# Hybrid layer: gated state-space and forget-gate attention branches, merged, projected and normalised

A Trainium2 kernel in Tile, and a series of changes to it. Each change is traced through the code, then its result is given.

The kernel normalises and transposes `x` into a high and low part, `hh` and `hl`, and every projection except that in `dt_and_f`, which packs both weight parts into one operand and takes two, is three TensorE matmuls per 128-row slice on operands split the same way. The state-space branch walks four groups of eight chunks in `ssd`, and the attention branch walks eight head pairs in `att_heads`; `_interleave` mixes other projections into the code order of both. ScalarE and VectorE evacuate PSUM, GpSimd does masks and some elementwise work, and early gates and the merged state-space result pass through the DRAM tiles `th_dram` and `ms_dram`. Tile derives every semaphore from the accesses in code order and gives a slot to a new tile after all accessors of the old one. `const`, `big`, `wp` and `gp` stay open throughout while `pro`, `ssm`, `bra`, `att`, `brb` and `fin` open one after another; of the about 208 KiB per partition that the Trainium skill's SBUF page calls usable, the pools share 207.84375 KiB.

## The inputs

The reference program's inputs, by name, type and shape:

~~~text
x: float32 [1, 1024, 1024]
pre_norm_g: float32 [1, 1024]
w_in: float32 [1, 1024, 9248]
conv_w: float32 [1, 4, 2048]
conv_b: float32 [1, 2048]
dt_bias: float32 [1, 16]
a_log: float32 [1, 16]
d_skip: float32 [1, 16]
ssm_norm_g: float32 [1, 1024]
fgate_b: float32 [1, 16]
w_branch_ssm: float32 [1, 1024, 1024]
w_branch_att: float32 [1, 1024, 1024]
w_out: float32 [1, 1024, 1024]
post_norm_g: float32 [1, 1024]
~~~

## The kernel

This version passes the check below.

~~~python
import itertools
from contextlib import ExitStack
import concourse.bass as bass
from concourse import mybir
from concourse._compat import with_exitstack
from concourse.masks import make_identity
F32 = mybir.dt.float32
F32R = mybir.dt.float32r
BF16 = mybir.dt.bfloat16
AF = mybir.ActivationFunctionType
ALU = mybir.AluOpType
AX = mybir.AxisListType
PSUM = bass.MemoryType.PSUM
P = 128
T = 1024
D = 1024
NK = D // P
NT = T // P
HALF = 512
NG = 4
HEADS = 16
EPS = 1e-6
NEG = -1.0e30
EARLY_S = 4
EARLY_A = 8
OFF_Z, OFF_X, OFF_DT = 0, 1024, 3072
OFF_B, OFF_C = 2048, 2560
OFF_Q, OFF_K, OFF_V, OFF_F = 3088, 4112, 5136, 6160
OFF_ZA, OFF_GS, OFF_GA = 6176, 7200, 8224
def _unit_columns():
    cols = {}
    for i in range(8):
        cols["z", i] = OFF_Z + P * i
        cols["x", i] = OFF_X + P * i
        cols["q", i] = OFF_Q + P * i
        cols["k", i] = OFF_K + P * i
        cols["za", i] = OFF_ZA + P * i
        cols["gs", i] = OFF_GS + P * i
        cols["ga", i] = OFF_GA + P * i
    for g in range(NG):
        cols["b", g] = OFF_B + P * g
        cols["c", g] = OFF_C + P * g
    return cols
_COLS = _unit_columns()
_UNIT = {key: i for i, key in enumerate(_COLS)}
def _interleave(main, main_cost, fill, fill_cost):
    done = [0.0, 0.0]
    gens = [main, fill]
    cost = [main_cost, max(fill_cost, 1e-9)]
    live = [True, True]
    while any(live):
        w = 0 if done[0] / cost[0] <= done[1] / cost[1] else 1
        if not live[w]:
            w = 1 - w
        try:
            done[w] += next(gens[w])
        except StopIteration:
            live[w] = False
            done[w] = 1e9
def _chain(*gens):
    for g in gens:
        yield from g
def _run(gen):
    for _ in gen:
        pass
@with_exitstack
def hybrid_layer(ctx: ExitStack, tc, a, out, dbg=None):
    nc = tc.nc
    dbg = dbg or {}
    const = ctx.enter_context(tc.tile_pool(name="const", bufs=1))
    big = ctx.enter_context(tc.tile_pool(name="big", bufs=1))
    pmm = ctx.enter_context(tc.tile_pool(name="pmm", bufs=2, space=PSUM))
    wp = ctx.enter_context(tc.tile_pool(name="wp", bufs=2))
    gp = ctx.enter_context(tc.tile_pool(name="gp", bufs=2))
    ident = const.tile([P, P], F32, name="ident")
    make_identity(nc, ident)
    onesr = const.tile([P, P], F32R, name="onesr")
    ones = onesr.bitcast(F32)
    nc.vector.memset(ones, 1.0)
    tri = const.tile([P, P], F32, name="tri")
    nc.gpsimd.affine_select(tri, ones, [[1, P]], ALU.is_ge, 0.0, base=0, channel_multiplier=-1)
    stri = const.tile([P, P], F32, name="stri")
    nc.gpsimd.affine_select(stri, ones, [[-1, P]], ALU.is_gt, 0.0, base=0, channel_multiplier=1)
    strir = const.tile([P, P], F32R, name="strir")
    nc.vector.tensor_copy(strir, stri)
    cst = const.tile([P, 128], F32, name="cst")
    nc.scalar.dma_start(cst, a["cst"])
    cw = cst[:, 0:64].rearrange("p (i j) -> p i j", j=4)
    cb = cst[:, 64:80]
    preg = cst[:, 80:88]
    ng = cst[:, 88:96]
    dsk = cst[:, 96:104]
    alog = cst[:, 104:120]
    bdf = cst[0:32, 120:121]
    epst = const.tile([P, 1], F32, name="epst")
    nc.vector.memset(epst, EPS)
    warm = const.tile([P, 1], F32, name="warm")
    nc.scalar.activation(warm, epst, AF.Sqrt)
    eps4 = const.tile([P, 1], F32, name="eps4")
    nc.vector.memset(eps4, 4.0 * EPS)
    nc.vector.tensor_scalar(cst[:, 0:80], cst[:, 0:80], 0.5, None, ALU.mult)
    f_dram = tc.dram_tile([HEADS, 2, T], F32, name="f_dram")
    ms_dram = tc.dram_tile([NK, P, T], F32, name="ms_dram")
    th_dram = tc.dram_tile([EARLY_S + EARLY_A, P, T], F32, name="th_dram")
    def load_split(src, shape):
        raw = wp.tile(shape, F32, tag="raw", name="raw")
        nc.sync.dma_start(raw, src)
        wh = wp.tile(shape, F32R, tag="wh", bufs=3, name="wh")
        nc.scalar.activation(wh, raw, AF.Copy)
        wl = wp.tile(shape, F32R, tag="wl", bufs=3, name="wl")
        nc.vector.tensor_tensor(wl, raw, wh, ALU.subtract)
        return wh, wl
    hh = big.tile([P, NK, T], F32R, tag="bigh", name="hh")
    hl = big.tile([P, NK, T], F32R, tag="bigl", name="hl")
    hhs = [hh[:, k, :] for k in range(NK)]
    hls = [hl[:, k, :] for k in range(NK)]
    def half(ch):
        return slice(ch * HALF, (ch + 1) * HALF)
    def product(src, xh, xl, evac, order=(0, 1), tiles={}):
        wh, wl = load_split(src, [P, NK, P])
        for ch in order:
            sl = half(ch)
            if ch in tiles:
                ps = tiles[ch]()
            else:
                ps = pmm.tile([P, HALF], F32, tag="mm", name="ps_in")
            for k in range(NK):
                nc.tensor.matmul(ps, wh[:, k, :], xh[k][:, sl], start=(k == 0), stop=False)
                nc.tensor.matmul(ps, wh[:, k, :], xl[k][:, sl], start=False, stop=False)
                nc.tensor.matmul(ps, wl[:, k, :], xh[k][:, sl], start=False, stop=(k == NK - 1))
            evac(ch, sl, ps)
            yield 5.2
    def project(key, evac, order=(0, 1), tiles={}):
        return product(a["wu"][_UNIT[key]], hhs, hls, evac, order, tiles)
    def early_gate(key, i):
        def evac(ch, sl, ps):
            th = gp.tile([P, HALF], F32, tag="th", name="th")
            nc.scalar.activation(th, ps, AF.Tanh, scale=0.5)
            nc.gpsimd.dma_start(th_dram[i, :, sl], th)
        return project(key, evac)
    def split_and_gate(src, pool, name, base, early):
        yh = [pool.tile([P, T], F32R, name=f"yh{i}") for i in range(NK)]
        yl = [pool.tile([P, T], F32R, name=f"yl{i}") for i in range(NK)]
        def split(i):
            nc.scalar.activation(yh[i], src[:, i, :], AF.Copy)
            nc.vector.tensor_tensor(yl[i], src[:, i, :], yh[i], ALU.subtract)
        for i in range(early, NK):
            split(i)
            def evac(ch, sl, ps, i=i):
                nc.scalar.activation(src[:, i, sl], ps, AF.Tanh, scale=0.5)
            _run(project((name, i), evac))
        for i in range(early):
            split(i)
            nc.gpsimd.dma_start(src[:, i, :], th_dram[base + i])
        return yh, yl
    def gate(ps):
        th = gp.tile([P, HALF], F32, tag="th", name="th")
        nc.scalar.activation(th, ps, AF.Tanh, scale=0.5)
        nc.vector.scalar_tensor_tensor(th, th, 1.0, ps, ALU.add, ALU.mult)
        return th
    dtn = const.tile([P, NT, 32], F32, name="dtn")
    da = const.tile([P, NT, HEADS], F32, name="da")
    dah = const.tile([P, NT, HEADS], F32R, name="dah")
    dal = const.tile([P, NT, HEADS], F32R, name="dal")
    tend = const.tile([P, NT, HEADS], F32, name="tend")
    cdec = const.tile([P, NT, HEADS], F32, name="cdec")
    with tc.tile_pool(name="pro", bufs=1, reuse_waits="tile") as pro, tc.tile_pool(
        name="prop", bufs=4, space=PSUM, reuse_waits="tile"
    ) as prop:
        ss = pro.tile([P, NT], F32, name="ss")
        rstd = pro.tile([P, NT], F32, name="rstd")
        for hf in range(2):
            xs_ = []
            for j in range(4):
                t = hf * 4 + j
                xt = pro.tile([P, D], F32, tag="xt", bufs=8, name="xt")
                nc.sync.dma_start(xt, a["x"][t * P : (t + 1) * P, :])
                sqt = pro.tile([P, D], F32, tag="sqt", bufs=1, name="sqt")
                nc.scalar.activation(sqt, xt, AF.Square, accum_out=ss[:, t : t + 1])
                nc.scalar.activation(rstd[:, t : t + 1], ss[:, t : t + 1], AF.Sqrt, bias=epst, scale=1.0 / D)
                nc.vector.reciprocal(rstd[:, t : t + 1], rstd[:, t : t + 1])
                nc.vector.tensor_scalar(xt, xt, rstd[:, t : t + 1], None, ALU.mult)
                xs_.append(xt)
            sl = half(hf)
            for k in range(NK):
                pt = prop.tile([P, HALF], F32, tag="pt", name="pt")
                for j in range(4):
                    nc.tensor.transpose(pt[:, j * P : (j + 1) * P], xs_[j][:, k * P : (k + 1) * P], ident)
                g = preg[:, k : k + 1]
                if k % 4 == 3:
                    nc.vector.tensor_scalar(hh[:, k, sl], pt, g, None, ALU.mult)
                else:
                    nc.scalar.activation(hh[:, k, sl], pt, AF.Copy, scale=g)
                nc.vector.scalar_tensor_tensor(
                    hl[:, k, sl], pt, g, hh[:, k, sl], ALU.mult, ALU.subtract
                )
    def dt_and_f(pp):
        scr = big.tile([P, NK, T], F32, tag="m", name="scr")
        dft = scr[0:32, 0, :]
        fc = scr[0:HEADS, 1, :]
        fr = scr[0:HEADS, 2:4, :]
        wdf = scr[:, 4, 0:256].rearrange("p (k c) -> p k c", k=NK)
        lo = scr[0:32, 4, 512:1024]
        u, zz, z2 = (scr[:, 5, 256 * n : 256 * n + 256].rearrange("p (c h) -> p c h", c=NT) for n in range(3))
        w_ea = scr[:, 6, 0 : 256 + HEADS]
        w = w_ea[:, 0:256].rearrange("p (c h) -> p c h", c=NT)
        ea = w_ea[:, 256:]
        nc.sync.dma_start(wdf, a["wdf"])
        nc.vector.tensor_scalar(ea, alog, -1.0, None, ALU.mult)
        dl = wp.tile([P, NK, P], F32R, tag="wh", bufs=3, name="dl")
        nc.vector.memset(dl[:, :, 64:128].bitcast(F32), 0.0)
        nc.vector.tensor_copy(dl[:, :, 0:32], wdf)
        nc.vector.tensor_tensor(dl[:, :, 32:64], wdf, dl[:, :, 0:32], ALU.subtract)
        for ch in range(2):
            sl = half(ch)
            ps = pmm.tile([P, HALF], F32, tag="mm", name="ps_df")
            for k in range(NK):
                nc.tensor.matmul(ps, dl[:, k, :], hh[:, k, sl], start=(k == 0), stop=False)
                nc.tensor.matmul(ps, dl[:, k, :], hl[:, k, sl], start=False, stop=(k == NK - 1))
            nc.scalar.activation(lo, ps[32:64, :], AF.Identity, bias=bdf)
            nc.vector.tensor_tensor(dft[:, sl], ps[0:32, :], lo, ALU.add)
        pt = pp.tile([P, HALF], F32, tag="tr", bufs=2, name="pt_df")
        for c in range(NT):
            nc.tensor.transpose(pt[:, c * 32 : (c + 1) * 32], dft[:, c * P : (c + 1) * P], ident[0:32, 0:32])
        nc.vector.tensor_copy(u, pt[:, 0 : NT * 32].rearrange("p (c h) -> p c h", c=NT))
        nc.vector.scalar_tensor_tensor(w, u, -1.0, u, ALU.mult, ALU.max)
        nc.scalar.activation(w_ea, w_ea, AF.Exp, scale=-1.0)
        nc.vector.tensor_scalar(zz, w, 2.0, None, ALU.add)
        nc.vector.reciprocal(zz, zz)
        nc.vector.tensor_tensor(zz, zz, w, ALU.mult)
        nc.vector.tensor_tensor(z2, zz, zz, ALU.mult)
        nc.vector.tensor_scalar(w, z2, 1.0 / 17.0, 1.0 / 15.0, ALU.mult, ALU.add)
        for n in (13, 11, 9, 7, 5, 3, 1):
            nc.vector.tensor_tensor(w, w, z2, ALU.mult)
            nc.vector.tensor_scalar(w, w, 1.0 / n, None, ALU.add)
        nc.vector.tensor_tensor(w, w, zz, ALU.mult)
        nc.vector.tensor_scalar(z2[:, :, 0:16], u[:, :, 0:16], 0.0, None, ALU.max)
        nc.vector.tensor_scalar(z2[:, :, 16:32], u[:, :, 16:32], 0.0, None, ALU.min)
        nc.vector.scalar_tensor_tensor(
            dtn[:, :, 0:16], w[:, :, 0:16], 2.0, z2[:, :, 0:16], ALU.mult, ALU.add
        )
        nc.vector.scalar_tensor_tensor(
            dtn[:, :, 16:32], w[:, :, 16:32], -2.0, z2[:, :, 16:32], ALU.mult, ALU.add
        )
        nc.vector.scalar_tensor_tensor(
            da, dtn[:, :, 0:16], -1.0, ea.unsqueeze(1).to_broadcast([P, NT, HEADS]), ALU.mult, ALU.mult
        )
        nc.vector.tensor_copy(dah, da)
        nc.vector.tensor_tensor(dal, da, dah, ALU.subtract)
        pe_ = pp.tile([P, HALF], F32, tag="tr", bufs=2, name="pt_te")
        nc.tensor.matmul(pe_[:, 0:P], stri, da.rearrange("p c h -> p (c h)"), start=True, stop=True)
        nc.tensor.matmul(pe_[:, P : 2 * P], ones, da.rearrange("p c h -> p (c h)"), start=True, stop=True)
        nc.scalar.activation(tend, pe_[:, 0:P].rearrange("p (c h) -> p c h", c=NT), AF.Exp)
        nc.scalar.activation(cdec, pe_[:, P : 2 * P].rearrange("p (c h) -> p c h", c=NT), AF.Exp)
        for ch in range(2):
            pf = pp.tile([P, HALF], F32, tag="tr", bufs=2, name="pt_f")
            for j in range(4):
                c = ch * 4 + j
                nc.tensor.matmul(
                    pf[0:HEADS, j * P : (j + 1) * P], dtn[:, c, 16:32], tri, start=True, stop=True
                )
            for j in range(4):
                c = ch * 4 + j
                if c == 0:
                    nc.vector.tensor_copy(fc[:, 0:P], pf[0:HEADS, 0:P])
                else:
                    nc.vector.tensor_scalar(
                        fc[:, c * P : (c + 1) * P], pf[0:HEADS, j * P : (j + 1) * P],
                        fc[:, c * P - 1 : c * P], None, ALU.add,
                    )
        nc.vector.tensor_scalar(fr[:, 0, :].bitcast(F32R), fc, -1.0, None, ALU.mult)
        nc.vector.scalar_tensor_tensor(
            fr[:, 1, :].bitcast(F32R), fc, -1.0, fr[:, 0, :], ALU.mult, ALU.subtract
        )
        nc.sync.dma_start(f_dram, fr)
        if "dtn" in dbg:
            nc.sync.dma_start(dbg["dtn"], dtn)
            nc.sync.dma_start(dbg["fc"], fc)
    with tc.tile_pool(name="ssm", bufs=1, reuse_waits="tile") as sp, tc.tile_pool(
        name="ssmp", bufs=1, space=PSUM, reuse_waits="tile"
    ) as pp:
        def conv_unit(key, tile_idx, dst):
            before = [None]
            def evac(ch, sl, ps):
                up = sp.tile([P, HALF + 4], F32, tag="u", bufs=2, name="up")
                if ch == 0:
                    nc.vector.memset(up[:, 0:3], 0.0)
                else:
                    nc.vector.tensor_copy(up[:, 0:3], before[0][:, HALF : HALF + 3])
                before[0] = up
                nc.scalar.activation(up[:, 3 : HALF + 3], ps, AF.Copy)
                d = dst[:, sl]
                nc.vector.tensor_scalar(
                    d, up[:, 3 : HALF + 3], cw[:, tile_idx, 3:4], cb[:, tile_idx : tile_idx + 1], ALU.mult, ALU.add
                )
                for j in (2, 1, 0):
                    nc.vector.scalar_tensor_tensor(
                        d, up[:, j : j + HALF], cw[:, tile_idx, j : j + 1], d, ALU.mult, ALU.add
                    )
                th = gp.tile([P, HALF], F32, tag="th", name="th")
                nc.scalar.activation(th, d, AF.Tanh)
                nc.vector.scalar_tensor_tensor(d, th, 1.0, d, ALU.add, ALU.mult)
            return project(key, evac)
        groups = {}
        def xbc(g):
            xs = [sp.tile([P, T], F32, tag="xs", bufs=4, name=f"xs{j}") for j in range(2)]
            bt = sp.tile([P, T], F32, tag="bt", bufs=2, name="bt")
            ct = sp.tile([P, T], F32, tag="ct", bufs=2, name="ct")
            groups[g] = (xs, bt, ct)
            yield from conv_unit(("b", g), 8 + g, bt)
            yield from conv_unit(("c", g), 12 + g, ct)
            for j in range(2):
                yield from conv_unit(("x", 2 * g + j), 2 * g + j, xs[j])
        def ssd(g):
            xs, bt, ct = groups[g]
            hs = slice(4 * g, 4 * g + 4)
            prev = None
            yps = None
            for c in range(NT):
                cs = slice(c * P, (c + 1) * P)
                rh = sp.tile([P, 4, P], F32R, tag="rh", bufs=2, name="rh")
                rl = sp.tile([P, 4, P], F32R, tag="rl", bufs=2, name="rl")
                tri4 = tri.unsqueeze(1).to_broadcast([P, 4, P])
                nc.gpsimd.tensor_tensor(rh, tri4, dah[:, c, hs].unsqueeze(2).to_broadcast([P, 4, P]), ALU.mult)
                nc.gpsimd.tensor_tensor(rl, tri4, dal[:, c, hs].unsqueeze(2).to_broadcast([P, 4, P]), ALU.mult)
                tr = pp.tile([P, HALF], F32, tag="tr", bufs=2, name="tr")
                nc.tensor.transpose(tr[:, 0:P], xs[0][:, cs], ident)
                nc.tensor.transpose(tr[:, P : 2 * P], xs[1][:, cs], ident)
                xdt = sp.tile([P, 4, 64], F32, tag="xdt", bufs=2, name="xdt")
                nc.vector.tensor_tensor(
                    xdt, tr[:, 0 : 2 * P].rearrange("p (h d) -> p h d", h=4),
                    dtn[:, c, hs].unsqueeze(2).to_broadcast([P, 4, 64]), ALU.mult,
                )
                nc.tensor.matmul(tr[:, 3 * P :], bt[:, cs], ct[:, cs], start=True, stop=True)
                cbm = sp.tile([P, P], F32, tag="cbm", bufs=2, name="cbm")
                nc.vector.tensor_tensor(cbm, tr[:, 3 * P :], tri, ALU.mult)
                seg = pp.tile([P, 4, P], F32, tag="sg", bufs=2, name="seg")
                nc.tensor.matmul(seg, strir, rh, start=True, stop=False)
                nc.tensor.matmul(seg, strir, rl, start=False, stop=True)
                m4 = sp.tile([P, 4, P], F32, tag="m4", bufs=2, name="m4")
                nc.scalar.activation(m4, seg, AF.Exp)
                nc.vector.tensor_tensor(m4, m4, cbm.unsqueeze(1).to_broadcast([P, 4, P]), ALU.mult)
                if c > 0:
                    eps_ = pp.tile([P, 4, P], F32, tag="sg", bufs=2, name="eps_")
                    nc.tensor.matmul(eps_, onesr, rh, start=True, stop=False)
                    nc.tensor.matmul(eps_, onesr, rl, start=False, stop=True)
                    ce = sp.tile([P, 4, P], F32, tag="ce", bufs=2, name="ce")
                    nc.scalar.activation(ce, eps_, AF.Exp)
                    nc.gpsimd.tensor_tensor(ce, ce, ct[:, cs].unsqueeze(1).to_broadcast([P, 4, P]), ALU.mult)
                if c < NT - 1:
                    nc.tensor.transpose(tr[:, 2 * P : 3 * P], bt[:, cs], ident)
                    bn = sp.tile([P, P], F32, tag="bn", bufs=2, name="bn")
                    nc.scalar.activation(bn, tr[:, 2 * P : 3 * P], AF.Copy)
                    xe = sp.tile([P, 4, 64], F32, tag="xe", bufs=2, name="xe")
                    nc.gpsimd.tensor_tensor(
                        xe, xdt, tend[:, c, hs].unsqueeze(2).to_broadcast([P, 4, 64]), ALU.mult
                    )
                    st = pp.tile([P, 4, 64], F32, tag="st", bufs=1, name="st")
                    nc.tensor.matmul(st, bn, xe, start=True, stop=True)
                    new = sp.tile([P, 4, 64], F32, tag="prev", bufs=3, name="new")
                    if c == 0:
                        nc.vector.tensor_copy(new, st)
                    else:
                        nc.gpsimd.tensor_tensor(
                            new, prev, cdec[:, c, hs].unsqueeze(2).to_broadcast([P, 4, 64]), ALU.mult
                        )
                        nc.vector.tensor_tensor(new, new, st, ALU.add)
                if c % 2 == 0:
                    yps = pp.tile([P, 2, 2 * P], F32, tag="y", bufs=1, name="yps")
                cc = slice((c % 2) * P, (c % 2 + 1) * P)
                for j in range(2):
                    for e in range(2):
                        h = 2 * j + e
                        nc.tensor.matmul(
                            yps[e * 64 : e * 64 + 64, j, cc], xdt[:, h, :], m4[:, h, :], start=True, stop=(c == 0)
                        )
                    if c > 0:
                        for e in range(2):
                            h = 2 * j + e
                            nc.tensor.matmul(
                                yps[e * 64 : e * 64 + 64, j, cc], prev[:, h, :], ce[:, h, :], start=False, stop=True
                            )
                if c < NT - 1:
                    prev = new
                if c % 2 == 1:
                    c2 = slice((c - 1) * P, (c + 1) * P)
                    for j in range(2):
                        i = 2 * g + j
                        nc.vector.scalar_tensor_tensor(
                            xs[j][:, c2], xs[j][:, c2], dsk[:, i : i + 1], yps[:, j, :], ALU.mult, ALU.add
                        )
                yield 3.5
        def z_gate(g):
            xs = groups[g][0]
            for j in range(2):
                def evac(ch, sl, ps, j=j):
                    th = gate(ps)
                    nc.vector.tensor_tensor(xs[j][:, sl], xs[j][:, sl], th, ALU.mult)
                yield from project(("z", 2 * g + j), evac)
        def ssm_norm(g):
            xs = groups[g][0]
            for ch in range(2):
                sl = half(ch)
                s0 = sp.tile([P, HALF], F32, tag="s0", name="s0")
                s1 = sp.tile([P, HALF], F32, tag="s1", name="s1")
                nc.scalar.activation(s0, xs[0][:, sl], AF.Square)
                nc.scalar.activation(s1, xs[1][:, sl], AF.Square)
                nc.gpsimd.tensor_tensor(s0, s0, s1, ALU.add)
                sq = [sp.tile([P, HALF], F32R, name=f"sq{j}") for j in range(2)]
                nc.scalar.activation(sq[0], s0, AF.Copy)
                nc.gpsimd.tensor_tensor(sq[1], s0, sq[0], ALU.subtract)
                pv = pp.tile([P, HALF], F32, tag="tr", bufs=2, name="pv")
                for j in range(2):
                    nc.tensor.matmul(pv, onesr, sq[j], start=(j == 0), stop=(j == 1))
                nc.scalar.activation(s1, pv, AF.Sqrt, bias=eps4, scale=1.0 / 256.0)
                nc.vector.reciprocal(s1, s1)
                for j in range(2):
                    i = 2 * g + j
                    nc.vector.scalar_tensor_tensor(
                        ys[:, i, sl], xs[j][:, sl], ng[:, i : i + 1], s1, ALU.mult, ALU.mult
                    )
                yield 1.0
        dt_and_f(pp)
        ys = big.tile([P, NK, T], F32, tag="m", name="ys")
        _run(xbc(0))
        for g in range(NG):
            fill, cost = [], 0.0
            if g > 0:
                fill += [z_gate(g - 1), ssm_norm(g - 1)]
                cost += 22.8
            if g < NG - 1:
                fill.append(xbc(g + 1))
                cost += 41.6
            else:
                fill += [early_gate(("gs", i), i) for i in range(2)]
                cost += 20.8
            _interleave(ssd(g), 28.0, _chain(*fill), cost)
        _run(z_gate(NG - 1))
        _run(ssm_norm(NG - 1))
        for i in range(2, EARLY_S):
            _run(early_gate(("gs", i), i))
        if "yssm" in dbg:
            for i in range(NK):
                nc.sync.dma_start(dbg["yssm"][i], ys[:, i, :])
    with tc.tile_pool(name="bra", bufs=1, reuse_waits="tile") as bp:
        yh, yl = split_and_gate(ys, bp, "gs", 0, EARLY_S)
        for i in range(NK):
            def evac(ch, sl, ps, i=i):
                nc.vector.scalar_tensor_tensor(ys[:, i, sl], ys[:, i, sl], 1.0, ps, ALU.add, ALU.mult)
                nc.gpsimd.dma_start(ms_dram[i, :, sl], ys[:, i, sl])
            _run(product(a["wbs"][i], yh, yl, evac))
    ya = big.tile([P, NK, T], F32, tag="m", name="ya")
    with tc.tile_pool(name="att", bufs=1, reuse_waits="tile") as ap, tc.tile_pool(
        name="attp", bufs=1, space=PSUM, reuse_waits="tile"
    ) as pp:
        qa = [ap.tile([P, T], F32R, name=f"qa{e}") for e in range(2)]
        ka = [ap.tile([P, T], F32R, name=f"ka{e}") for e in range(2)]
        qb = [ap.tile([P, T], F32R, name=f"qb{e}") for e in range(2)]
        kb = [ap.tile([P, T], F32R, name=f"kb{e}") for e in range(2)]
        identb = ap.tile([P, P], BF16, name="identb")
        nc.vector.tensor_copy(identb, ident)
        maskb = ap.tile([P, P], BF16, name="maskb")
        mtmp = gp.tile([P, P], F32, tag="th", name="mtmp")
        nc.vector.tensor_scalar(mtmp, stri, 0.0, None, ALU.mult)
        nc.gpsimd.affine_select(mtmp, mtmp, [[-1, P]], ALU.is_ge, NEG, base=0, channel_multiplier=1)
        nc.vector.tensor_copy(maskb, mtmp)
        nc.vector.memset(qb[1][0:64, :].bitcast(F32), 0.0)
        nc.vector.memset(kb[1][0:64, :].bitcast(F32), 0.0)
        nc.vector.memset(qb[0][64:66, :].bitcast(F32), 1.0)
        nc.vector.memset(qb[1][0:2, :].bitcast(F32), 1.0)
        vs = {}
        def att_v(quad):
            for j in range(2):
                vs[2 * quad + j] = ap.tile([P, NT, P], F32, tag="v", bufs=3, name=f"v{j}")
            ws = [load_split(a["wv"][quad, j], [P, 4, 2 * P]) for j in range(2)]
            for t2 in range(NT // 2):
                ps = pmm.tile([P, 2, 2 * P], F32, tag="mm", name="ps_v")
                for j in range(2):
                    t = 2 * t2 + j
                    tsl = slice(t * P, (t + 1) * P)
                    for k in range(NK):
                        wh, wl = ws[k // 4]
                        nc.tensor.matmul(ps[:, j, :], hh[:, k, tsl], wh[:, k % 4, :], start=(k == 0), stop=False)
                        nc.tensor.matmul(ps[:, j, :], hh[:, k, tsl], wl[:, k % 4, :], start=False, stop=False)
                        nc.tensor.matmul(
                            ps[:, j, :], hl[:, k, tsl], wh[:, k % 4, :], start=False, stop=(k == NK - 1)
                        )
                for j in range(2):
                    nc.scalar.activation(
                        vs[2 * quad + j][:, 2 * t2 : 2 * t2 + 2, :], ps[:, :, j * P : (j + 1) * P], AF.Copy
                    )
                yield 5.2
        def att_qk(hp):
            def evac_q(ch, sl, ps):
                for e in range(2):
                    r = slice(64 * e, 64 * e + 64)
                    o = slice(64 * (1 - e), 64 * (1 - e) + 64)
                    nc.scalar.activation(qb[e][r, sl], ps[r, :], AF.Copy, scale=0.125)
                    nc.vector.scalar_tensor_tensor(
                        qa[e][o, sl], ps[r, :], 0.125, qb[e][r, sl], ALU.mult, ALU.subtract
                    )
                    nc.sync.dma_start(qa[e][r, sl].bitcast(F32), qb[e][r, sl].bitcast(F32))
            def evac_k(ch, sl, ps):
                for e in range(2):
                    r = slice(64 * e, 64 * e + 64)
                    o = slice(64 * (1 - e), 64 * (1 - e) + 64)
                    nc.scalar.activation(ka[e][r, sl], ps[r, :], AF.Copy)
                    nc.vector.tensor_tensor(kb[e][r, sl], ps[r, :], ka[e][r, sl], ALU.subtract)
                    nc.sync.dma_start(ka[e][o, sl].bitcast(F32), ka[e][r, sl].bitcast(F32))
                    r0 = 64 * (1 - e)
                    nc.sync.dma_start(kb[e][r0 : r0 + 2, sl].bitcast(F32), f_dram[2 * hp + e, :, sl])
            held = []
            tiles = {0: lambda: pp.tile([P, HALF], F32, tag="s", bufs=3, name="ps_qk")}
            gq = project(("q", hp), lambda *x: held.append((evac_q, x)), (1, 0), tiles)
            gk = project(("k", hp), lambda *x: held.append((evac_k, x)), (1, 0), tiles)
            def evacuate():
                for fn, x in held:
                    fn(*x)
                held.clear()
            def second():
                yield next(gq)
                yield next(gk)
            def first():
                for g in (gq, gk):
                    next(g)
                    evacuate()
            return second, evacuate, first
        def att_heads(hp):
            v = vs.pop(hp)
            av = None
            for i in range(NT - 1, -1, -1):
                isl = slice(i * P, (i + 1) * P)
                n = (i + 1) * P
                cuts = (0, n) if n <= HALF else (0, 384, n) if n == 640 else (0, HALF, n)
                spans = list(zip(cuts[:-1], cuts[1:]))
                pts = []
                for e in range(2):
                    kk = slice(0, 66) if e == 0 else slice(0, 128)
                    nm = ap.tile([P, 3], F32, tag="nm", bufs=4, name="nm")
                    sm = ap.tile([P, 2], F32, tag="sm", bufs=4, name="sm")
                    ss_ = []
                    for j, (c0, c1) in enumerate(spans):
                        s = pp.tile([P, HALF], F32, tag="s", bufs=3, name="s")
                        ss_.append(s)
                        w = c1 - c0
                        last = c1 == n
                        nc.tensor.matmul(s[:, 0:w], qa[e][:, isl], ka[e][:, c0:c1], start=True, stop=False)
                        nc.tensor.matmul(s[:, 0:w], qb[e][kk, isl], kb[e][kk, c0:c1], start=False, stop=not last)
                        if last:
                            nc.tensor.matmul(s[:, w - P : w], identb, maskb, start=False, stop=True)
                        nc.vector.tensor_reduce(nm[:, j : j + 1], s[:, 0:w], AX.X, ALU.max, negate=True)
                    if len(spans) == 2:
                        nc.vector.tensor_tensor(nm[:, 2:3], nm[:, 0:1], nm[:, 1:2], ALU.min)
                    bias = nm[:, 2:3] if len(spans) == 2 else nm[:, 0:1]
                    p = ap.tile([P, NT, P], F32, tag="p", bufs=3, name="p")
                    pf = p.rearrange("p b q -> p (b q)")[:, 0:n]
                    for j, (c0, c1) in enumerate(spans):
                        nc.scalar.activation(
                            pf[:, c0:c1], ss_[j][:, 0 : c1 - c0], AF.Exp, bias=bias, accum_out=sm[:, j : j + 1]
                        )
                    if len(spans) == 2:
                        nc.vector.tensor_tensor(sm[:, 0:1], sm[:, 0:1], sm[:, 1:2], ALU.add)
                    sm = sm[:, 0:1]
                    nc.vector.reciprocal(sm, sm)
                    nc.gpsimd.tensor_scalar(pf, pf, sm, 0.5, ALU.mult, ALU.mult)
                    hp_pts = []
                    for b0 in range(0, i + 1, 4):
                        nb = min(4, i + 1 - b0)
                        tp = pp.tile([P, 4, P], F32, tag="t", bufs=2, name="tp")
                        for b in range(nb):
                            nc.tensor.transpose(tp[:, b, :], p[:, b0 + b, :], ident)
                        pt = ap.tile([P, 4, P], F32, tag="pt", bufs=6, name="pt")
                        if (e + b0 // 4) % 2 == 0:
                            nc.vector.tensor_copy(pt[:, 0:nb, :], tp[:, 0:nb, :])
                        else:
                            nc.scalar.activation(pt[:, 0:nb, :], tp[:, 0:nb, :], AF.Copy)
                        hp_pts.append(pt)
                    pts.append(hp_pts)
                if i % 4 == 3:
                    av = pp.tile([P, HALF], F32, tag="av", bufs=1, name="av")
                asl = slice((i % 4) * P, (i % 4 + 1) * P)
                for b in range(i + 1):
                    for e in range(2):
                        h0 = e * 64
                        nc.tensor.matmul(
                            av[e * 64 : e * 64 + 64, asl], v[:, b, h0 : h0 + 64], pts[e][b // 4][:, b % 4, :],
                            start=(b == 0), stop=(b == i),
                        )
                if i % 4 == 0:
                    nc.scalar.activation(ya[:, hp, half(i // 4)], av, AF.Copy)
                yield 0.6 * (i + 1)
        def att_gate(hp):
            def evac(ch, sl, ps):
                th = gate(ps)
                nc.vector.tensor_tensor(ya[:, hp, sl], ya[:, hp, sl], th, ALU.mult)
            return project(("za", hp), evac)
        _run(att_v(0))
        second, evacuate, first = att_qk(0)
        _run(second())
        evacuate()
        first()
        early = _chain(*[early_gate(("ga", i), EARLY_S + i) for i in range(EARLY_A)])
        def weave(*gens):
            for steps in zip(*gens):
                yield from steps
        for hp in range(8):
            heads = att_heads(hp)
            za = att_gate(hp - 1) if hp > 0 else iter(())
            ga = itertools.islice(early, 0 if hp == 5 else 2)
            if hp < 7:
                second, evacuate, first = att_qk(hp + 1)
                if hp % 2 == 1:
                    fills = _chain(att_v((hp + 1) // 2), second()), _chain(za, ga)
                    costs = 31.2, 10.4 if hp == 5 else 20.8
                else:
                    fills = _chain(weave(za, ga) if hp > 0 else ga, second()), iter(())
                    costs = 31.2 if hp > 0 else 20.8, 0.0
                _interleave(itertools.islice(heads, 4), 15.6, fills[0], costs[0])
                evacuate()
                _interleave(heads, 6.0, fills[1], costs[1])
                first()
            else:
                _interleave(heads, 21.6, _chain(za, ga), 20.8)
        _run(att_gate(7))
        _run(early)
        if "yatt" in dbg:
            for i in range(NK):
                nc.sync.dma_start(dbg["yatt"][i], ya[:, i, :])
    with tc.tile_pool(name="brb", bufs=1, reuse_waits="tile") as bp:
        yh, yl = split_and_gate(ya, bp, "ga", EARLY_S, EARLY_A)
        mh = big.tile([P, NK, T], F32R, tag="bigh", name="mh")
        ml = big.tile([P, NK, T], F32R, tag="bigl", name="ml")
        for i in range(NK):
            def evac(ch, sl, ps, i=i):
                msr = bp.tile([P, HALF], F32, tag="msr", bufs=2, name="msr")
                nc.gpsimd.dma_start(msr, ms_dram[i, :, sl])
                m = ya[:, i, sl]
                nc.vector.scalar_tensor_tensor(m, m, 1.0, ps, ALU.add, ALU.mult)
                nc.vector.tensor_tensor(m, m, msr, ALU.add)
                nc.scalar.activation(mh[:, i, sl], m, AF.Copy)
                nc.vector.tensor_tensor(ml[:, i, sl], m, mh[:, i, sl], ALU.subtract)
            _run(product(a["wba"][i], yh, yl, evac))
        if "merged" in dbg:
            for i in range(NK):
                nc.sync.dma_start(dbg["merged"][i], ya[:, i, :])
    with tc.tile_pool(name="fin", bufs=1, reuse_waits="tile") as fp, tc.tile_pool(
        name="finp", bufs=6, space=PSUM, reuse_waits="tile"
    ) as pp:
        wo = [load_split(a["wo"][k * P : (k + 1) * P, :], [P, D]) for k in range(3)]
        woh = fp.tile([P, NK - 3, D], F32R, name="woh")
        wol = fp.tile([P, NK - 3, D], F32R, name="wol")
        for k in range(3, NK):
            raw = wp.tile([P, D], F32, tag="raw", name="raw")
            nc.sync.dma_start(raw, a["wo"][k * P : (k + 1) * P, :])
            nc.scalar.activation(woh[:, k - 3, :], raw, AF.Copy)
            nc.vector.tensor_tensor(wol[:, k - 3, :], raw, woh[:, k - 3, :], ALU.subtract)
            wo.append((woh[:, k - 3, :], wol[:, k - 3, :]))
        postg = fp.tile([P, D], F32, name="postg")
        nc.gpsimd.dma_start(postg, a["postg"])
        def out_mm(po, t, k, chs=(0, 1)):
            tsl = slice(t * P, (t + 1) * P)
            wh, wl = wo[k]
            for ch in chs:
                sl = half(ch)
                nc.tensor.matmul(po[ch], mh[:, k, tsl], wh[:, sl], start=(k == 0), stop=False)
                nc.tensor.matmul(po[ch], mh[:, k, tsl], wl[:, sl], start=False, stop=False)
                nc.tensor.matmul(po[ch], ml[:, k, tsl], wh[:, sl], start=False, stop=(k == NK - 1))
        def finish(po, t):
            tsl = slice(t * P, (t + 1) * P)
            xr = fp.tile([P, D], F32, tag="xr", bufs=2, name="xr")
            nc.gpsimd.dma_start(xr, a["x"][tsl, :])
            ot = fp.tile([P, D], F32, tag="ot", bufs=3, name="ot")
            sq = fp.tile([P, HALF], F32, tag="sq", bufs=2, name="sq")
            ssq = gp.tile([P, 2], F32, tag="ssq", name="ssq")
            for ch in range(2):
                sl = half(ch)
                nc.scalar.activation(sq, po[ch], AF.Square, accum_out=ssq[:, ch : ch + 1])
                nc.vector.tensor_tensor(ot[:, sl], po[ch], postg[:, sl], ALU.mult)
            r = ssq[:, 0:1]
            nc.vector.tensor_tensor(r, r, ssq[:, 1:2], ALU.add)
            nc.scalar.activation(r, r, AF.Sqrt, bias=eps4, scale=1.0 / D)
            nc.vector.reciprocal(r, r)
            for ch in range(2):
                sl = half(ch)
                nc.vector.scalar_tensor_tensor(ot[:, sl], ot[:, sl], r, xr[:, sl], ALU.mult, ALU.add)
                (nc.sync, nc.scalar)[ch].dma_start(out[tsl, sl], ot[:, sl])
        def out_tiles():
            return [pp.tile([P, HALF], F32, tag="po", name="po") for _ in range(2)]
        pos = [out_tiles() for t in range(3)]
        for k in range(NK):
            for t in range(3):
                out_mm(pos[t], t, k)
        for t in range(3):
            finish(pos[t], t)
        for t in range(3, NT):
            po = out_tiles()
            for ch in range(2):
                for k in range(NK):
                    out_mm(po, t, k, (ch,))
            finish(po, t)
def _layout(inp):
    import numpy as np
    f = {k: np.asarray(v) for k, v in inp.items()}
    w_in = f["w_in"][0].reshape(NK, P, -1)
    r = {"x": f["x"][0]}
    r["wu"] = np.stack([w_in[:, :, c : c + P].transpose(1, 0, 2) for c in _COLS.values()])
    wv = w_in[:, :, OFF_V : OFF_V + D].reshape(2, 4, P, 4, 2 * P)
    r["wv"] = wv.transpose(3, 0, 2, 1, 4)
    r["wdf"] = np.concatenate(
        [w_in[:, :, OFF_DT : OFF_DT + HEADS], w_in[:, :, OFF_F : OFF_F + HEADS]], axis=2
    ).transpose(1, 0, 2)
    cst = np.zeros((P, 128), np.float32)
    cst[:, 0:64] = f["conv_w"][0].reshape(4, 16, P).transpose(2, 1, 0).reshape(P, 64)
    cst[:, 64:80] = f["conv_b"][0].reshape(16, P).T
    cst[:, 80:88] = f["pre_norm_g"][0].reshape(NK, P).T
    cst[:, 88:96] = f["ssm_norm_g"][0].reshape(NK, P).T
    cst[:, 96:104] = np.repeat(f["d_skip"][0], 64).reshape(NK, P).T
    cst[:, 104:120] = f["a_log"][0]
    cst[0:16, 120] = f["dt_bias"][0]
    cst[16:32, 120] = f["fgate_b"][0]
    r["cst"] = cst
    r["postg"] = np.broadcast_to(f["post_norm_g"][0], (P, D))
    for key, name in (("wbs", "w_branch_ssm"), ("wba", "w_branch_att")):
        r[key] = f[name][0].reshape(NK, P, NK, P).transpose(2, 1, 0, 3)
    r["wo"] = f["w_out"][0]
    return {k: np.ascontiguousarray(v) for k, v in r.items()}
def kernel(**inputs):
    import concourse.bacc as bacc
    import concourse.tile as tile
    from concourse.bass_utils import run_bass_kernel_spmd
    arrays = _layout(inputs)
    nc = bacc.Bacc("TRN2", target_bir_lowering=False, num_devices=1)
    aps = {
        k: nc.dram_tensor(f"in_{k}", v.shape, mybir.dt.from_np(v.dtype), kind="ExternalInput").ap()
        for k, v in arrays.items()
    }
    o = nc.dram_tensor("out_0_dram", (T, D), F32, kind="ExternalOutput").ap()
    with tile.TileContext(nc, schedule_with_timeline_sim=True) as tc:
        hybrid_layer(tc, aps, o)
    r = run_bass_kernel_spmd(nc, [{f"in_{k}": v for k, v in arrays.items()}], core_ids=[0])
    return r.results[0]["out_0_dram"].reshape(1, T, D)
~~~

## The check

Each version is built for the chip and then run in the instruction-level simulator with its race detector on. The run must end, and the outputs must be finite and agree with the reference within bounds. A version can fail by a data race (a PSUM bank conflict among them), a semaphore race, a deadlock, NaN or inf, wrong values, a read of memory that it has not written, or a refusal by the build. The simulator fills memory that was never written with NaN and refuses most reads of bytes that still belong to an earlier tile. Tile gives a tile its slot at its first write; tiles of one tag take their slots in the order in which the code first writes them, while other ready work may be reordered; a deadlock over slots is found when the kernel is built.

## Change 1, to the kernel above

~~~diff
--- before.py
+++ after.py
@@ -23,6 +23,7 @@
 NEG = -1.0e30
 EARLY_S = 4
 EARLY_A = 8
+EARLY_GA = {0: (0,), 2: (1,), 4: (2,), 6: (3,), 7: (4, 5), 8: (6, 7)}
 OFF_Z, OFF_X, OFF_DT = 0, 1024, 3072
 OFF_B, OFF_C = 2048, 2560
 OFF_Q, OFF_K, OFF_V, OFF_F = 3088, 4112, 5136, 6160
@@ -406,12 +407,8 @@
                 nc.scalar.activation(s0, xs[0][:, sl], AF.Square)
                 nc.scalar.activation(s1, xs[1][:, sl], AF.Square)
                 nc.gpsimd.tensor_tensor(s0, s0, s1, ALU.add)
-                sq = [sp.tile([P, HALF], F32R, name=f"sq{j}") for j in range(2)]
-                nc.scalar.activation(sq[0], s0, AF.Copy)
-                nc.gpsimd.tensor_tensor(sq[1], s0, sq[0], ALU.subtract)
                 pv = pp.tile([P, HALF], F32, tag="tr", bufs=2, name="pv")
-                for j in range(2):
-                    nc.tensor.matmul(pv, onesr, sq[j], start=(j == 0), stop=(j == 1))
+                nc.tensor.matmul(pv, ones, s0, start=True, stop=True)
                 nc.scalar.activation(s1, pv, AF.Sqrt, bias=eps4, scale=1.0 / 256.0)
                 nc.vector.reciprocal(s1, s1)
                 for j in range(2):
~~~

The change adds an `EARLY_GA` table and, in `ssm_norm`, replaces the split pair `sq` and its two matmuls by one F32 matmul of `ones` with `s0`. Two things are to be checked: whether the single start-and-stop matmul gives `pv` the full sum at sufficient precision, and whether the one `s0` slot stays intact until that matmul has read it.

`s0` holds, per partition, the squares of `xs[0]` and `xs[1]` added, so 128 partitions carry the group's 256 channels. The removed `sq` pair fed F32R operands: a rounded value and its remainder. The new matmul reads `ones`, the F32 view filled with 1.0, and the F32 `s0`, so nothing is rounded into F32R first; `pe_[:, P : 2 * P]` is already formed by such a matmul. One instruction contracts all 128 rows into 512 fp32 columns, one bank, and the Trainium skill's TensorE page gives fp32 accumulation. `start=True` overwrites old contents, so `pv` is the whole sum.

`s0` has one slot, taken twice per group. Its accessors are the Square, the in-place GpSimd add and the matmul, so the Square of `ch` 1 waits for the matmul of `ch` 0. That matmul needs one of two `tr` slots, and an `ssd` step writes all accessors of its `tr` before it yields, earlier in the code; no circle closes. No line reads `EARLY_GA`, and `ssm` shrinks by 4 KiB.

Verdict: it passes the check.

Result: the version passed the check.

## Change 2, on top of change 1

~~~diff
--- before.py
+++ after.py
@@ -75,6 +75,8 @@
     gp = ctx.enter_context(tc.tile_pool(name="gp", bufs=2))
     ident = const.tile([P, P], F32, name="ident")
     make_identity(nc, ident)
+    identb = const.tile([P, P], BF16, name="identb")
+    nc.vector.tensor_copy(identb, ident)
     onesr = const.tile([P, P], F32R, name="onesr")
     ones = onesr.bitcast(F32)
     nc.vector.memset(ones, 1.0)
@@ -84,6 +86,11 @@
     nc.gpsimd.affine_select(stri, ones, [[-1, P]], ALU.is_gt, 0.0, base=0, channel_multiplier=1)
     strir = const.tile([P, P], F32R, name="strir")
     nc.vector.tensor_copy(strir, stri)
+    maskb = const.tile([P, P], BF16, name="maskb")
+    mtmp = gp.tile([P, P], F32, tag="th", name="mtmp")
+    nc.vector.tensor_scalar(mtmp, stri, 0.0, None, ALU.mult)
+    nc.gpsimd.affine_select(mtmp, mtmp, [[-1, P]], ALU.is_ge, NEG, base=0, channel_multiplier=1)
+    nc.vector.tensor_copy(maskb, mtmp)
     cst = const.tile([P, 128], F32, name="cst")
     nc.scalar.dma_start(cst, a["cst"])
     cw = cst[:, 0:64].rearrange("p (i j) -> p i j", j=4)
@@ -454,13 +461,6 @@
         ka = [ap.tile([P, T], F32R, name=f"ka{e}") for e in range(2)]
         qb = [ap.tile([P, T], F32R, name=f"qb{e}") for e in range(2)]
         kb = [ap.tile([P, T], F32R, name=f"kb{e}") for e in range(2)]
-        identb = ap.tile([P, P], BF16, name="identb")
-        nc.vector.tensor_copy(identb, ident)
-        maskb = ap.tile([P, P], BF16, name="maskb")
-        mtmp = gp.tile([P, P], F32, tag="th", name="mtmp")
-        nc.vector.tensor_scalar(mtmp, stri, 0.0, None, ALU.mult)
-        nc.gpsimd.affine_select(mtmp, mtmp, [[-1, P]], ALU.is_ge, NEG, base=0, channel_multiplier=1)
-        nc.vector.tensor_copy(maskb, mtmp)
         nc.vector.memset(qb[1][0:64, :].bitcast(F32), 0.0)
         nc.vector.memset(kb[1][0:64, :].bitcast(F32), 0.0)
         nc.vector.memset(qb[0][64:66, :].bitcast(F32), 1.0)
@@ -596,30 +596,22 @@
         _run(second())
         evacuate()
         first()
-        early = _chain(*[early_gate(("ga", i), EARLY_S + i) for i in range(EARLY_A)])
-        def weave(*gens):
-            for steps in zip(*gens):
-                yield from steps
         for hp in range(8):
             heads = att_heads(hp)
-            za = att_gate(hp - 1) if hp > 0 else iter(())
-            ga = itertools.islice(early, 0 if hp == 5 else 2)
+            za = [att_gate(hp - 1)] if hp > 0 else []
+            early = [early_gate(("ga", i), EARLY_S + i) for i in EARLY_GA.get(hp, ())]
             if hp < 7:
+                v = [att_v((hp + 1) // 2)] if hp % 2 == 1 else early
                 second, evacuate, first = att_qk(hp + 1)
-                if hp % 2 == 1:
-                    fills = _chain(att_v((hp + 1) // 2), second()), _chain(za, ga)
-                    costs = 31.2, 10.4 if hp == 5 else 20.8
-                else:
-                    fills = _chain(weave(za, ga) if hp > 0 else ga, second()), iter(())
-                    costs = 31.2 if hp > 0 else 20.8, 0.0
-                _interleave(itertools.islice(heads, 4), 15.6, fills[0], costs[0])
+                _interleave(itertools.islice(heads, 4), 15.6, _chain(*v, second()), 31.2 if hp % 2 else 10.4 + 10.4 * len(v))
                 evacuate()
-                _interleave(heads, 6.0, fills[1], costs[1])
+                _interleave(heads, 6.0, _chain(*za), 10.4)
                 first()
             else:
-                _interleave(heads, 21.6, _chain(za, ga), 20.8)
+                _interleave(heads, 21.6, _chain(*za, *early), 10.4 + 10.4 * len(early))
         _run(att_gate(7))
-        _run(early)
+        for i in EARLY_GA[8]:
+            _run(early_gate(("ga", i), EARLY_S + i))
         if "yatt" in dbg:
             for i in range(NK):
                 nc.sync.dma_start(dbg["yatt"][i], ya[:, i, :])
~~~

The change builds `identb` and `maskb` once in `const` and replaces the shared `early` generator and `weave` by gates scheduled from `EARLY_GA`. Two things are to be checked: whether every `ga` slice of `th_dram` is written before `split_and_gate` loads it, and whether the three `wh` and `wl` slots suffice while `gq` and `gk` stay suspended between `second` and `first`.

`EARLY_GA` lists 0 to 7 once each, under keys 0, 2, 4, 6, 7 and 8. For even `hp` the list `early` becomes `v` and enters `_chain(*v, second())`; for `hp` 7 it follows `za`; key 8 runs after the loop. Keys 1, 3 and 5 are absent, so no gate is dropped where `v` is `att_v`. `_interleave` drains both generators, and each gate evacuates two halves: 16 writes fill `th_dram[4]` to `th_dram[11]`, all before the `split_and_gate` call on `ya` in code order, and Tile orders its loads behind them.

`second` loads weights for `gq` and `gk`, which hold two of the three `wh` and `wl` slots until `first`. Between them only `za` loads weights, one `att_gate`, and takes the third. `att_v` or the early gate precedes `second`, with its matmuls already written, so its slots come free.

`const` grows to 7.09375 KiB and `att` falls to 68.25; with `big`, `wp` and `gp` that phase needs 207.40625 of 207.84375 KiB. `identb` and `maskb` are filled at the start and persist.

Verdict: it passes the check.

Result: the version passed the check.

## Change 3, on top of change 1

~~~diff
--- before.py
+++ after.py
@@ -75,6 +75,8 @@
     gp = ctx.enter_context(tc.tile_pool(name="gp", bufs=2))
     ident = const.tile([P, P], F32, name="ident")
     make_identity(nc, ident)
+    identb = const.tile([P, P], BF16, name="identb")
+    nc.vector.tensor_copy(identb, ident)
     onesr = const.tile([P, P], F32R, name="onesr")
     ones = onesr.bitcast(F32)
     nc.vector.memset(ones, 1.0)
@@ -84,6 +86,11 @@
     nc.gpsimd.affine_select(stri, ones, [[-1, P]], ALU.is_gt, 0.0, base=0, channel_multiplier=1)
     strir = const.tile([P, P], F32R, name="strir")
     nc.vector.tensor_copy(strir, stri)
+    maskb = const.tile([P, P], BF16, name="maskb")
+    mtmp = gp.tile([P, P], F32, tag="th", name="mtmp")
+    nc.vector.tensor_scalar(mtmp, stri, 0.0, None, ALU.mult)
+    nc.gpsimd.affine_select(mtmp, mtmp, [[-1, P]], ALU.is_ge, NEG, base=0, channel_multiplier=1)
+    nc.vector.tensor_copy(maskb, mtmp)
     cst = const.tile([P, 128], F32, name="cst")
     nc.scalar.dma_start(cst, a["cst"])
     cw = cst[:, 0:64].rearrange("p (i j) -> p i j", j=4)
@@ -454,13 +461,6 @@
         ka = [ap.tile([P, T], F32R, name=f"ka{e}") for e in range(2)]
         qb = [ap.tile([P, T], F32R, name=f"qb{e}") for e in range(2)]
         kb = [ap.tile([P, T], F32R, name=f"kb{e}") for e in range(2)]
-        identb = ap.tile([P, P], BF16, name="identb")
-        nc.vector.tensor_copy(identb, ident)
-        maskb = ap.tile([P, P], BF16, name="maskb")
-        mtmp = gp.tile([P, P], F32, tag="th", name="mtmp")
-        nc.vector.tensor_scalar(mtmp, stri, 0.0, None, ALU.mult)
-        nc.gpsimd.affine_select(mtmp, mtmp, [[-1, P]], ALU.is_ge, NEG, base=0, channel_multiplier=1)
-        nc.vector.tensor_copy(maskb, mtmp)
         nc.vector.memset(qb[1][0:64, :].bitcast(F32), 0.0)
         nc.vector.memset(kb[1][0:64, :].bitcast(F32), 0.0)
         nc.vector.memset(qb[0][64:66, :].bitcast(F32), 1.0)
~~~

The change moves the building of `identb`, `maskb` and the temporary `mtmp` from the attention block to the start of the kernel, placing the two masks in `const`. Two things are to be checked: whether `const` with both masks fits SBUF beside every later pool, and whether `maskb` is complete before the `th` slot of `mtmp` passes to a later tile.

The two masks are 256 bytes each, so `const` grows from 6.59375 to 7.09375 KiB, and with `big` 96, `wp` 32 and `gp` 4.0625 the permanent part is 139.15625. `att` keeps eight `qa`, `ka`, `qb` and `kb` tiles of 4 KiB, `v`, `p` and `pt` at 12 KiB each, and 256 bytes of `nm` and `sm`: 68.25, for 207.40625 in all. `ssm` without `sq` is 65.0625, `bra` 64, `brb` and `fin` 68 each. The largest total, 207.40625, lies under the 207.84375 KiB that the pools have.

`mtmp` takes one of two `th` slots. VectorE writes it from `stri`, GpSimd's `affine_select` rewrites it in place, and `nc.vector.tensor_copy(maskb, mtmp)` reads it last; Tile orders these three and releases the slot only after them. Apart from `mtmp` itself they read `stri` alone, a `const` tile, so none waits for a later `th` tile. `maskb` and `identb` have slots of their own in `const`, open to the end, and `att_heads` finds both names in the enclosing function.

Verdict: it passes the check.

Result: the version passed the check.

## Change 4, to the kernel above

~~~diff
--- before.py
+++ after.py
@@ -83,6 +83,11 @@
     nc.gpsimd.affine_select(stri, ones, [[-1, P]], ALU.is_gt, 0.0, base=0, channel_multiplier=1)
     strir = const.tile([P, P], F32R, name="strir")
     nc.vector.tensor_copy(strir, stri)
+    maskb = const.tile([P, P], BF16, name="maskb")
+    mtmp = gp.tile([P, P], F32, tag="th", name="mtmp")
+    nc.vector.tensor_scalar(mtmp, stri, 0.0, None, ALU.mult)
+    nc.gpsimd.affine_select(mtmp, mtmp, [[-1, P]], ALU.is_ge, NEG, base=0, channel_multiplier=1)
+    nc.vector.tensor_copy(maskb, mtmp)
     cst = const.tile([P, 128], F32, name="cst")
     nc.scalar.dma_start(cst, a["cst"])
     cw = cst[:, 0:64].rearrange("p (i j) -> p i j", j=4)
~~~

The change builds a `maskb` in `const` at the start of the kernel through an `mtmp` in the `th` tag, while the attention block still builds its own. Two things are to be checked: whether SBUF holds the added `const` tile at the fullest point of the `ssm` and `att` pools, and whether the early `mtmp` frees its `th` slot for the later `th` tiles.

`maskb` is [128, 128] in BF16, 256 bytes of each partition, and `const` is never closed. Its earlier tiles come to 6752 bytes, so it now needs 7008, which is 6.84375 KiB. `mtmp` adds nothing: its 512 bytes sit in a `th` slot already sized for [P, HALF] in F32. With `big` at 96 KiB, `wp` at 32 and `gp` at 4.0625, the space held throughout is 138.90625 KiB.

`ssm` needs 65 KiB for `xs`, `bt`, `ct`, the chunk tiles from `rh` to `prev`, and `s0`, `s1`, `sq0` and `sq1`, plus 4160 bytes for two `u` slots of 516 floats rounded to 2080 bytes: 69.0625 KiB. That makes 207.96875 KiB. The pools share 207.84375, so 128 bytes are missing at the fullest point.

The last access to the early `mtmp` is `nc.vector.tensor_copy(maskb, mtmp)`, fed from `stri` alone, so its slot would pass on without a circle. The lack of room stands before that: the pool `ssm` cannot be placed.

Verdict: the build refuses it.

Result: the version was refused by the build.

~~~text
ValueError: Not enough space for pool "ssm" with 69.0625 kb per partition, max_allocated=0 in MemoryType.SB. There was 68.9375 kb per partition left
  Pool allocated at kernel.py:284
  line 744, in kernel: hybrid_layer(tc, aps, o)
~~~

## Change 5, on top of change 2

~~~diff
--- before.py
+++ after.py
@@ -461,6 +461,13 @@
         ka = [ap.tile([P, T], F32R, name=f"ka{e}") for e in range(2)]
         qb = [ap.tile([P, T], F32R, name=f"qb{e}") for e in range(2)]
         kb = [ap.tile([P, T], F32R, name=f"kb{e}") for e in range(2)]
+        identb = ap.tile([P, P], BF16, name="identb")
+        nc.vector.tensor_copy(identb, ident)
+        maskb = ap.tile([P, P], BF16, name="maskb")
+        mtmp = gp.tile([P, P], F32, tag="th", name="mtmp")
+        nc.vector.tensor_scalar(mtmp, stri, 0.0, None, ALU.mult)
+        nc.gpsimd.affine_select(mtmp, mtmp, [[-1, P]], ALU.is_ge, NEG, base=0, channel_multiplier=1)
+        nc.vector.tensor_copy(maskb, mtmp)
         nc.vector.memset(qb[1][0:64, :].bitcast(F32), 0.0)
         nc.vector.memset(kb[1][0:64, :].bitcast(F32), 0.0)
         nc.vector.memset(qb[0][64:66, :].bitcast(F32), 1.0)
~~~

The change builds `identb` and `maskb` again in the `att` pool, through a second `mtmp`, while the copies in `const` remain. Two things are to be checked: whether the `att` pool with these two tiles fits SBUF beside `const`, `big`, `wp` and `gp`, and whether the `identb` and `maskb` that `att_heads` reads are fully written before its mask matmul.

`const` in the version it starts from already holds one `identb` and one `maskb`, 7.09375 KiB in all. `big` adds 96, `wp` 32 and `gp` 4.0625: 139.15625 KiB. `ssm`, without an `sq` pair, needs 65.0625 and fits, and its space is free again when `att` opens. In `att` the eight `qa`, `ka`, `qb` and `kb` tiles take 32 KiB, `v` three slots of 4, `p` three of 4, `pt` six of 2, and `nm` and `sm` four 32-byte slots each, which is 68.25 KiB. The new `identb` and `maskb` add 512 bytes: 68.75. The total is 207.90625 KiB against 207.84375 for the pools, an excess of 64 bytes.

The writes themselves are in order. The names are rebound to the `ap` tiles, filled by `tensor_copy` from `ident` and from the second `mtmp`, before the first `att_heads` step, and Tile would make the mask matmul wait for them. The masks now stand twice in SBUF during attention, and the pool `att` finds no room.

Verdict: the build refuses it.

Result: the version was refused by the build.

~~~text
ValueError: Not enough space for pool "att" with 68.75 kb per partition, max_allocated=0 in MemoryType.SB. There was 68.6875 kb per partition left
  Pool allocated at kernel.py:457
  line 735, in kernel: hybrid_layer(tc, aps, o)
~~~
